# Separate slot pool for short-lived staging tiles, generator-interleaved residual, modulation and hidden-load stages, and a new split final normalisation

A Trainium2 kernel in Tile, reviewed for correctness before it was run.

## The reference

~~~python
import math
import jax
import jax.numpy as jnp
from jax import lax
import numpy as np
D_MODEL = 1024
BATCH = 1
SEQ = 2048
DEPTH = 1
GRID_W = 64
CTX_LEN = 256
N_MIXERS = 4
D_FF = 4 * D_MODEL
N_MOD = 6
EPS = 1e-6
CONV_W = 3
HG_HEAD_DIM = 128
HG_HEADS = D_MODEL // HG_HEAD_DIM
HG_CHUNK = 32
S5_GROUP = 16
S5_GROUPS = D_MODEL // S5_GROUP
S5_STATE = 64
S5_DT_MIN = 1e-3
S5_DT_MAX = 1e-1
NA_HEADS = 16
NA_HEAD_DIM = D_MODEL // NA_HEADS
NA_ROWS = 8
NA_COLS = 16
NA_STRIP = 2 * NA_COLS
kernel_name = 'hybrid_interleaved_dit_block'
def _layers_of(mixer):
    return len(range(mixer, DEPTH, N_MIXERS))
def rmsnorm(x, g):
    xf = x.astype(jnp.float32)
    y = xf * lax.rsqrt(jnp.mean(xf * xf, axis=-1, keepdims=True) + EPS)
    return (y * g.astype(jnp.float32)).astype(x.dtype)
def modulate(h, shift, scale):
    return h * (1 + scale) + shift
def squared_relu_mlp(h, w_in, w_out):
    return jnp.square(jax.nn.relu(h @ w_in)) @ w_out
def depthwise_conv3(u, w):
    return lax.conv_general_dilated(u, w.astype(u.dtype)[:, None, :], window_strides=(1,),
                                    padding=((1, 1),), dimension_numbers=('NWC', 'WIO', 'NWC'),
                                    feature_group_count=u.shape[-1])
def short_gated_conv(h, w_in, conv_w, w_out):
    b_gate, c_gate, v = jnp.split(h @ w_in, 3, axis=-1)
    return (b_gate * depthwise_conv3(c_gate * v, conv_w)) @ w_out
def gla_chunked(q, k, v, log_f, s0):
    bsz, seq, nh, dk = q.shape
    dv = v.shape[-1]
    nc = seq // HG_CHUNK
    def chunks(t):
        return t.reshape(bsz, nc, HG_CHUNK, nh, t.shape[-1]).transpose(1, 0, 3, 2, 4)
    qc, kc, vc = chunks(q.astype(jnp.float32)), chunks(k.astype(jnp.float32)), chunks(v)
    b = jnp.cumsum(chunks(log_f.astype(jnp.float32)), axis=3)
    b_mid = b[:, :, :, HG_CHUNK // 2 - 1:HG_CHUNK // 2]
    b_last = b[:, :, :, -1:]
    scores = jnp.einsum('nbhtk,nbhsk->nbhts', qc * jnp.exp(b - b_mid), kc * jnp.exp(b_mid - b))
    prefix = jnp.tril(jnp.ones((HG_CHUNK, HG_CHUNK), dtype=bool))
    o_intra = jnp.einsum('nbhts,nbhsv->nbhtv', jnp.where(prefix, scores, 0.0), vc)
    q_out = qc * jnp.exp(b)
    k_state = kc * jnp.exp(b_last - b)
    decay_chunk = jnp.exp(b_last[:, :, :, 0, :])
    def step(s, xs):
        q_o, k_s, v_s, a = xs
        o = jnp.einsum('bhtk,bhkv->bhtv', q_o, s)
        s = a[..., None] * s + jnp.einsum('bhtk,bhtv->bhkv', k_s, v_s)
        return s, o
    s_fin, o_inter = lax.scan(step, s0, (q_out, k_state, vc, decay_chunk))
    o = (o_intra + o_inter).transpose(1, 0, 3, 2, 4).reshape(bsz, seq, nh, dv)
    return o, s_fin
def hgrn2_mixer(h_ctx, h_lat, w_in, lower_bound, g_norm, w_out, ctx_out):
    bsz = h_lat.shape[0]
    s0 = jnp.zeros((bsz, HG_HEADS, HG_HEAD_DIM, HG_HEAD_DIM), jnp.float32)
    def heads(t):
        return t.reshape(*t.shape[:2], HG_HEADS, HG_HEAD_DIM)
    def forget(t):
        f = lower_bound + (1 - lower_bound) * jax.nn.sigmoid(t.astype(jnp.float32))
        return heads(1 - f), heads(jnp.log(f))
    def project(h):
        q, inp, gate, f_fwd, f_bwd = jnp.split(h @ w_in, 5, axis=-1)
        return heads(q), heads(inp), gate, forget(f_fwd), forget(f_bwd)
    def flip(t):
        return t[:, ::-1]
    qc, vc, gc, (kcf, lcf), (kcb, lcb) = project(h_ctx)
    ql, vl, gl, (klf, llf), (klb, llb) = project(h_lat)
    oc_f, st_f = gla_chunked(qc, kcf, vc, lcf, s0)
    ol_f, _ = gla_chunked(ql, klf, vl, llf, st_f)
    oc_b, st_b = gla_chunked(flip(qc), flip(kcb), flip(vc), flip(lcb), s0)
    ol_b, _ = gla_chunked(flip(ql), flip(klb), flip(vl), flip(llb), st_b)
    def readout(o, gate):
        o = rmsnorm(o, g_norm.reshape(HG_HEADS, HG_HEAD_DIM))
        o = o.reshape(*o.shape[:2], D_MODEL).astype(gate.dtype)
        return (o * jax.nn.silu(gate)) @ w_out
    y_lat = readout(ol_f + flip(ol_b), gl)
    y_ctx = readout(oc_f + flip(oc_b), gc) if ctx_out else None
    return y_ctx, y_lat
def s5_discretise(lam_re, lam_im, log_dt, b_re, b_im):
    lam_re = jnp.minimum(lam_re.astype(jnp.float32), -1e-4)
    lam_im = lam_im.astype(jnp.float32)
    dt = jnp.exp(log_dt.astype(jnp.float32))[:, None]
    mag = jnp.exp(lam_re * dt)
    a_re, a_im = mag * jnp.cos(lam_im * dt), mag * jnp.sin(lam_im * dt)
    den = lam_re * lam_re + lam_im * lam_im
    f_re = ((a_re - 1) * lam_re + a_im * lam_im) / den
    f_im = (a_im * lam_re - (a_re - 1) * lam_im) / den
    b_re, b_im = b_re.astype(jnp.float32), b_im.astype(jnp.float32)
    bb_re = f_re[..., None] * b_re - f_im[..., None] * b_im
    bb_im = f_re[..., None] * b_im + f_im[..., None] * b_re
    return a_re, a_im, bb_re, bb_im
def s5_scan(bu_re, bu_im, a_re, a_im, init, reverse):
    if init is not None:
        i_re, i_im = init
        first = -1 if reverse else 0
        bu_re = bu_re.at[:, first].add(a_re * i_re - a_im * i_im)
        bu_im = bu_im.at[:, first].add(a_re * i_im + a_im * i_re)
    seq = bu_re.shape[1]
    a_seq_re = jnp.broadcast_to(a_re, (1, seq) + a_re.shape)
    a_seq_im = jnp.broadcast_to(a_im, (1, seq) + a_im.shape)
    def combine(e1, e2):
        a1r, a1i, b1r, b1i = e1
        a2r, a2i, b2r, b2i = e2
        return (a2r * a1r - a2i * a1i, a2r * a1i + a2i * a1r,
                a2r * b1r - a2i * b1i + b2r, a2r * b1i + a2i * b1r + b2i)
    _, _, x_re, x_im = lax.associative_scan(combine, (a_seq_re, a_seq_im, bu_re, bu_im),
                                            axis=1, reverse=reverse)
    return x_re, x_im
def s5_mixer(h_ctx, h_lat, lam_re, lam_im, log_dt, b_re, b_im, c_re, c_im, d_skip, w_glu, ctx_out):
    def grouped(h):
        return h.reshape(*h.shape[:2], S5_GROUPS, S5_GROUP).astype(jnp.float32)
    u_c, u_l = grouped(h_ctx), grouped(h_lat)
    d = d_skip.reshape(S5_GROUPS, S5_GROUP).astype(jnp.float32)
    y_c, y_l = d * u_c, d * u_l
    for direction in range(2):
        reverse = direction == 1
        a_re, a_im, bb_re, bb_im = s5_discretise(lam_re[direction], lam_im[direction],
                                                 log_dt[direction], b_re, b_im)
        cr, ci = c_re[direction].astype(jnp.float32), c_im[direction].astype(jnp.float32)
        def drive(u):
            return (jnp.einsum('bsgc,gnc->bsgn', u, bb_re), jnp.einsum('bsgc,gnc->bsgn', u, bb_im))
        def readout(xr, xi):
            return jnp.einsum('bsgn,gcn->bsgc', xr, cr) - jnp.einsum('bsgn,gcn->bsgc', xi, ci)
        xc_re, xc_im = s5_scan(*drive(u_c), a_re, a_im, None, reverse)
        end = 0 if reverse else -1
        xl_re, xl_im = s5_scan(*drive(u_l), a_re, a_im, (xc_re[:, end], xc_im[:, end]), reverse)
        y_l = y_l + readout(xl_re, xl_im)
        if ctx_out:
            y_c = y_c + readout(xc_re, xc_im)
    def glu(y):
        z = jax.nn.gelu(y.reshape(*y.shape[:2], D_MODEL)).astype(w_glu.dtype)
        val, gate = jnp.split(z @ w_glu, 2, axis=-1)
        return val * jax.nn.sigmoid(gate)
    return (glu(y_c) if ctx_out else None), glu(y_l)
def neighbourhood_attention(h_ctx, h_lat, w_qkv, rpb, w_out, ctx_out):
    bsz, seq, _ = h_lat.shape
    rows = seq // GRID_W
    kr = min(NA_ROWS, rows)
    n_cb = GRID_W // NA_COLS
    n_loc = kr * NA_STRIP
    scale = NA_HEAD_DIM ** -0.5
    def heads(t):
        return t.reshape(*t.shape[:2], NA_HEADS, NA_HEAD_DIM)
    q_l, k_l, v_l = (heads(t) for t in jnp.split(h_lat @ w_qkv, 3, axis=-1))
    k_c, v_c = (heads(t) for t in jnp.split(h_ctx @ w_qkv[:, D_MODEL:], 2, axis=-1))
    r = jnp.arange(rows)
    key_rows = jnp.clip(r - kr // 2, 0, rows - kr)[:, None] + jnp.arange(kr)
    qcol = (jnp.arange(n_cb) * NA_COLS)[:, None] + jnp.arange(NA_COLS)
    key_cols = (jnp.clip(jnp.arange(n_cb) * NA_COLS - NA_COLS // 2, 0, GRID_W - NA_STRIP)[:, None]
                + jnp.arange(NA_STRIP))
    q_start = jnp.clip(qcol - NA_COLS // 2, 0, GRID_W - NA_COLS)[..., None]
    kcol = key_cols[:, None, :]
    in_win = jnp.tile((kcol >= q_start) & (kcol < q_start + NA_COLS), (1, 1, kr))
    dr = key_rows - r[:, None] + (NA_ROWS - 1)
    dc = jnp.clip(kcol - qcol[..., None], 1 - NA_COLS, NA_COLS - 1) + (NA_COLS - 1)
    bias = rpb[:, dr[:, None, None, :, None], dc[None, :, :, None, :]]
    bias = bias.reshape(NA_HEADS, rows, n_cb, NA_COLS, n_loc).astype(jnp.float32)
    def gather(t):
        g = t.reshape(bsz, rows, GRID_W, NA_HEADS, NA_HEAD_DIM)
        g = g[:, key_rows[:, None, :, None], key_cols[None, :, None, :]]
        return g.reshape(bsz, rows, n_cb, n_loc, NA_HEADS, NA_HEAD_DIM)
    q_b = q_l.reshape(bsz, rows, n_cb, NA_COLS, NA_HEADS, NA_HEAD_DIM)
    k_win, v_win = gather(k_l), gather(v_l)
    s_loc = jnp.einsum('brjqhd,brjkhd->bhrjqk', q_b, k_win).astype(jnp.float32) * scale + bias
    s_loc = jnp.where(in_win, s_loc, -jnp.inf)
    s_ctx = jnp.einsum('brjqhd,bkhd->bhrjqk', q_b, k_c).astype(jnp.float32) * scale
    p = jax.nn.softmax(jnp.concatenate([s_loc, s_ctx], axis=-1), axis=-1).astype(v_l.dtype)
    o = (jnp.einsum('bhrjqk,brjkhd->brjqhd', p[..., :n_loc], v_win)
         + jnp.einsum('bhrjqk,bkhd->brjqhd', p[..., n_loc:], v_c))
    y_lat = o.reshape(bsz, seq, D_MODEL) @ w_out
    y_ctx = None
    if ctx_out:
        q_c = heads(h_ctx @ w_qkv[:, :D_MODEL])
        s_cc = jnp.einsum('bqhd,bkhd->bhqk', q_c, k_c).astype(jnp.float32) * scale
        p_cc = jax.nn.softmax(s_cc, axis=-1).astype(v_c.dtype)
        o_c = jnp.einsum('bhqk,bkhd->bqhd', p_cc, v_c)
        y_ctx = o_c.reshape(bsz, h_ctx.shape[1], D_MODEL) @ w_out
    return y_ctx, y_lat
def setup_inputs(seed: int = 0) -> dict:
    key = jax.random.key(seed)
    keys = iter(jax.random.split(key, 32))
    f32 = jnp.float32
    def normal(shape, std):
        return jax.random.normal(next(keys), shape, f32) * std
    n_a, n_b, n_c, n_d = (_layers_of(m) for m in range(N_MIXERS))
    d = D_MODEL
    lam_shape = (n_c, 2, S5_GROUPS, S5_STATE)
    return {
        'x': normal((BATCH, SEQ, d), 1.0),
        'c': normal((BATCH, d), 1.0),
        'ctx': normal((BATCH, CTX_LEN, d), 1.0),
        'c_ctx': normal((d,), 1.0),
        'ada_w': normal((DEPTH, d, N_MOD * d), 0.5 * d ** -0.5),
        'ada_b': normal((DEPTH, N_MOD * d), 0.02),
        'norm_gains': 1.0 + normal((DEPTH, 4, d), 0.02),
        'mlp_w_in': normal((DEPTH, d, D_FF), d ** -0.5),
        'mlp_w_out': normal((DEPTH, D_FF, d), D_FF ** -0.5),
        'sc_w_in': normal((n_a, d, 3 * d), d ** -0.5),
        'sc_conv': normal((n_a, CONV_W, d), CONV_W ** -0.5),
        'sc_w_out': normal((n_a, d, d), d ** -0.5),
        'hg_w_in': normal((n_b, d, 5 * d), d ** -0.5),
        'hg_lower_bound': normal((DEPTH, d), 0.1),
        'hg_norm': 1.0 + normal((n_b, d), 0.02),
        'hg_w_out': normal((n_b, d, d), d ** -0.5),
        's5_lam_re': -0.5 + normal(lam_shape, 0.01),
        's5_lam_im': math.pi * jnp.arange(S5_STATE, dtype=f32) + normal(lam_shape, 0.01),
        's5_log_dt': jax.random.uniform(next(keys), (n_c, 2, S5_GROUPS), f32,
                                        math.log(S5_DT_MIN), math.log(S5_DT_MAX)),
        's5_b_re': normal((n_c, S5_GROUPS, S5_STATE, S5_GROUP), (2 * S5_GROUP) ** -0.5),
        's5_b_im': normal((n_c, S5_GROUPS, S5_STATE, S5_GROUP), (2 * S5_GROUP) ** -0.5),
        's5_c_re': normal((n_c, 2, S5_GROUPS, S5_GROUP, S5_STATE), (2 * S5_STATE) ** -0.5),
        's5_c_im': normal((n_c, 2, S5_GROUPS, S5_GROUP, S5_STATE), (2 * S5_STATE) ** -0.5),
        's5_d': normal((n_c, d), 1.0),
        's5_w_glu': normal((n_c, d, 2 * d), d ** -0.5),
        'na_w_qkv': normal((n_d, d, 3 * d), d ** -0.5),
        'na_rpb': normal((n_d, NA_HEADS, 2 * NA_ROWS - 1, 2 * NA_COLS - 1), 0.1),
        'na_w_out': normal((n_d, d, d), d ** -0.5),
    }
def reference(x, c, ctx, c_ctx, ada_w, ada_b, norm_gains, mlp_w_in, mlp_w_out,
              sc_w_in, sc_conv, sc_w_out, hg_w_in, hg_lower_bound, hg_norm, hg_w_out,
              s5_lam_re, s5_lam_im, s5_log_dt, s5_b_re, s5_b_im, s5_c_re, s5_c_im, s5_d, s5_w_glu,
              na_w_qkv, na_rpb, na_w_out):
    lb_all = jnp.cumsum(jax.nn.softmax(hg_lower_bound.astype(jnp.float32), axis=0), axis=0)
    lb_all = lb_all - lb_all[0]
    h_lat, h_ctx = x, ctx
    for i in range(DEPTH):
        kind, j = i % N_MIXERS, i // N_MIXERS
        ctx_out = i < DEPTH - 1
        mod_lat = [m[:, None, :] for m in jnp.split(jax.nn.silu(c) @ ada_w[i] + ada_b[i], N_MOD, axis=-1)]
        mod_ctx = jnp.split(jax.nn.silu(c_ctx) @ ada_w[i] + ada_b[i], N_MOD, axis=-1)
        g_pre, g_post, g_pre_ff, g_post_ff = norm_gains[i]
        a_lat = modulate(rmsnorm(h_lat, g_pre), mod_lat[0], mod_lat[1])
        a_ctx = modulate(rmsnorm(h_ctx, g_pre), mod_ctx[0], mod_ctx[1]) if (ctx_out or kind != 0) else None
        if kind == 0:
            y_lat = short_gated_conv(a_lat, sc_w_in[j], sc_conv[j], sc_w_out[j])
            y_ctx = short_gated_conv(a_ctx, sc_w_in[j], sc_conv[j], sc_w_out[j]) if ctx_out else None
        elif kind == 1:
            y_ctx, y_lat = hgrn2_mixer(a_ctx, a_lat, hg_w_in[j], lb_all[i], hg_norm[j], hg_w_out[j], ctx_out)
        elif kind == 2:
            y_ctx, y_lat = s5_mixer(a_ctx, a_lat, s5_lam_re[j], s5_lam_im[j], s5_log_dt[j], s5_b_re[j],
                                    s5_b_im[j], s5_c_re[j], s5_c_im[j], s5_d[j], s5_w_glu[j], ctx_out)
        else:
            y_ctx, y_lat = neighbourhood_attention(a_ctx, a_lat, na_w_qkv[j], na_rpb[j], na_w_out[j], ctx_out)
        h_lat = h_lat + mod_lat[2] * rmsnorm(y_lat.astype(h_lat.dtype), g_post)
        if ctx_out:
            h_ctx = h_ctx + mod_ctx[2] * rmsnorm(y_ctx.astype(h_ctx.dtype), g_post)
        f_lat = squared_relu_mlp(modulate(rmsnorm(h_lat, g_pre_ff), mod_lat[3], mod_lat[4]), mlp_w_in[i], mlp_w_out[i])
        h_lat = h_lat + mod_lat[5] * rmsnorm(f_lat.astype(h_lat.dtype), g_post_ff)
        if ctx_out:
            f_ctx = squared_relu_mlp(modulate(rmsnorm(h_ctx, g_pre_ff), mod_ctx[3], mod_ctx[4]), mlp_w_in[i], mlp_w_out[i])
            h_ctx = h_ctx + mod_ctx[5] * rmsnorm(f_ctx.astype(h_ctx.dtype), g_post_ff)
    return h_lat
_drawn_inputs = setup_inputs
def setup_inputs(seed=0):
    import zlib
    import numpy as np
    out = dict(_drawn_inputs(seed))
    spreads = {}
    factors = {'norm_gains': 3.828}
    for name, (base, spread) in spreads.items():
        noise = np.random.default_rng([zlib.crc32(name.encode()), seed]).standard_normal(out[name].shape)
        drawn = base * np.exp(spread * noise) if base else spread * noise
        out[name] = jnp.asarray(drawn.astype(out[name].dtype))
    for name, factor in factors.items():
        out[name] = (out[name] * factor).astype(out[name].dtype)
    return out
~~~

## The kernel before

This version passed the check below.

~~~python
from contextlib import ExitStack
import numpy as _np
import concourse.bass as bass
import concourse.tile as tile
from concourse import mybir
from concourse._compat import with_exitstack
F32 = mybir.dt.float32
F32R = mybir.dt.float32r
AF = mybir.ActivationFunctionType
ALU = mybir.AluOpType
P = 128
D = 1024
SEQ = 2048
DFF = 4096
KT = D // P
TB = 512
NB = SEQ // TB
KP = KT // 2
NS = NB // 2
NCH = DFF // D
EPS = 1e-6
PRODUCTS = (("a", "11", "11"), ("b", "S1", "T1"), ("a", "S2", "T2"), ("c", "12", "21"), ("a", "S3", "T3"),
            ("b", "S4", "22"), ("a", "22", "T4"))
TARGETS = ((0, 0, True), (1, 1, True), (0, 1, True), (0, 0, False), (1, 1, False), (0, 1, False), (1, 0, True))
@with_exitstack
def conv_block_kernel(ctx: ExitStack, tc: tile.TileContext, xt, c, cols, ada, w_first, w_sci, w_sco, w_in, w_out,
                      out):
    nc = tc.nc
    const = ctx.enter_context(tc.tile_pool(name="const", bufs=1))
    work = ctx.enter_context(tc.tile_pool(name="work", bufs=2))
    psum = ctx.enter_context(tc.tile_pool(name="psum", bufs=1, space=bass.MemoryType.PSUM))
    dram = ctx.enter_context(tc.tile_pool(name="dram", bufs=1, space=bass.MemoryType.DRAM))
    bufs = {"ts": 41, "wf": 4, "wr": 7}
    def sbuf(shape, dtype, tag, n, name):
        return work.tile(shape, dtype, tag=tag, bufs=n, name=name)
    def pair(name, tag="ts", dtype=F32):
        return sbuf([P, 2, TB], dtype, tag, bufs[tag], name)
    open_pairs = {}
    def half(kind, name):
        t = open_pairs.pop(kind, None)
        if t is not None:
            return t[:, 1]
        t = open_pairs[kind] = pair(name)
        return t[:, 0]
    def tmp_tile(name):
        return half("tmp", name)
    def stat_tile(name):
        return half("stat", name)
    def y_tiles(name):
        pairs = [pair(f"{name}_{i}") for i in range(KT // 2)]
        return [t[:, s] for t in pairs for s in range(2)]
    def load(src, name, tag="ts"):
        t = pair(name, tag)
        nc.sync.dma_start(t, src)
        return t
    def dram_pair(name):
        return dram.tile([P, 2, TB], F32, name=name)
    def halves(src, name, tag):
        hi, lo = pair(f"{name}_hi", tag, F32R), pair(f"{name}_lo", tag, F32R)
        split(hi, lo, src)
        return hi, lo
    def flat(t):
        return t.rearrange("p s n -> p (s n)")
    def acc_bank(name):
        return psum.tile([P, TB], F32, tag="acc", bufs=6, name=name)
    def tp_bank(name):
        return psum.tile([P, TB], F32, tag="tp", bufs=2, name=name)
    h_buf = [[dram_pair(f"hb{s}_{k}") for k in range(KT)] for s in range(NS)]
    r_buf = [dram_pair(f"rb{s}") for s in range(NS)]
    c_sb = flat(pair("c_sb"))
    nc.sync.dma_start(c_sb, bass.AP(tensor=c.tensor, offset=c.offset, ap=[[0, P], [1, D]]))
    xt0 = [load(xt[0, i], f"xt0_{i}") for i in range(KT // 2)]
    cols_sb = const.tile([P, 13, KT], F32, name="cols_sb")
    nc.sync.dma_start(cols_sb, cols)
    gain_sb, adab_sb, convw_sb = cols_sb[:, 0:4], cols_sb[:, 4:10], cols_sb[:, 10:13]
    onesf = const.tile([P, P], F32, name="onesf")
    nc.vector.memset(onesf, 1.0)
    zeros = tmp_tile("zeros")
    nc.vector.memset(zeros, 0.0)
    ones = const.tile([P, P], F32R, name="ones")
    nc.vector.tensor_copy(ones, onesf)
    silu = flat(pair("silu"))
    nc.scalar.activation(silu, c_sb, AF.Sigmoid)
    nc.vector.tensor_mul(silu, silu, c_sb)
    root_warm = const.tile([P, 1], F32, name="root_warm")
    nc.scalar.activation(root_warm, silu[:, 0:1], AF.Abs_reciprocal_sqrt)
    sb1 = const.tile([P, 2, KT], F32, name="sb1")
    nc.vector.tensor_scalar(sb1, adab_sb[:, 1:5:3, :], 1.0, None, op0=ALU.add)
    mods = const.tile([P, 6, KT], F32, name="mods")
    sh1, sc1, G2, sh2, sc2, G5 = (mods[:, m] for m in range(6))
    ucarry = const.tile([P, KT, 3], F32, name="ucarry")
    warm = acc_bank("warm")
    for i in range(5):
        nc.tensor.matmul(warm, onesf, zeros, start=True, stop=True)
    def split(dst_hi, dst_lo, src, eng=nc.vector):
        nc.scalar.copy(dst_hi, src)
        eng.tensor_sub(dst_lo, src, dst_hi.bitcast(F32))
    def load_weights(src, name, n=D, eng=nc.vector):
        raw, hi, lo = flat(pair(f"{name}_raw", "wf")), *(flat(pair(f"{name}_{x}", "wr", F32R)) for x in ("hi", "lo"))
        nc.sync.dma_start(raw[:, :n], src)
        split(hi[:, :n], lo[:, :n], raw[:, :n], eng)
        return hi, lo
    def terms(lhs, rhs):
        (lh, ll), (rh, rl) = lhs, rhs
        return (lh, rh), (lh, rl), (ll, rh)
    def mm3(ps, lhs, rhs, first, last):
        for i, (l, r) in enumerate(terms(lhs, rhs)):
            nc.tensor.matmul(ps, l, r, start=first and i == 0, stop=last and i == 2)
    def project(w, a, ps, ts=slice(0, TB)):
        for k in range(len(a)):
            s = slice(k * P, (k + 1) * P)
            mm3(ps, (w[0][:, s], w[1][:, s]), (a[k][0][:, ts], a[k][1][:, ts]), k == 0, k == len(a) - 1)
    class RootMean:
        def __init__(self, name, n=TB, apart=0, eng=nc.vector):
            self.name, self.n, self.acc, self.eps = name, n, None, EPS * D / P
            self.left, self.apart, self.eng = apart, None, eng
        def add(self, src):
            self.left -= 1
            sq = stat_tile(f"{self.name}_sq")[:, :self.n]
            nc.scalar.activation(sq, src, AF.Square)
            if self.left == 0:
                self.apart = sq
            elif self.acc is None:
                self.acc = sq
            elif self.eps:
                nc.vector.scalar_tensor_tensor(self.acc, sq, self.eps, self.acc, op0=ALU.add, op1=ALU.add)
                self.eps = 0
            else:
                self.eng.tensor_add(self.acc, self.acc, sq)
        def rows(self):
            name, n = self.name, self.n
            ps = tp_bank(f"{name}_ps")[:, :n]
            t = pair(f"{name}_parts", "ts", F32R)
            hi, lo = t[:, 0], t[:, 1]
            split(hi, lo, self.acc)
            nc.tensor.matmul(ps, ones, hi, start=True, stop=False)
            nc.tensor.matmul(ps, ones, lo, start=False, stop=True)
            return self.rows_of(ps)
        def sums(self):
            ps = tp_bank(f"{self.name}_ps")[:, :self.n]
            nc.tensor.matmul(ps, onesf, self.acc, start=True, stop=False)
            nc.tensor.matmul(ps, onesf, self.apart, start=False, stop=True)
            return ps
        def rows_of(self, ps):
            name, n = self.name, self.n
            v, c = stat_tile(f"{name}_v")[:, :n], stat_tile(f"{name}_c")[:, :n]
            nc.scalar.activation(c, ps, AF.Abs_reciprocal_sqrt, scale=1.0 / D)
            nc.vector.scalar_tensor_tensor(v, ps, -0.5 / D, c, op0=ALU.mult, op1=ALU.mult)
            nc.vector.tensor_mul(v, v, c)
            r = half("row", f"{name}_r")[:, :n]
            self.last = nc.vector.scalar_tensor_tensor(r, v, 1.5, c, op0=ALU.add, op1=ALU.mult)
            return r
    def scaled(src, k, r, sc, name):
        v = tmp_tile(f"{name}_v")
        return v, nc.vector.scalar_tensor_tensor(v, src, sc[:, k:k + 1], r, op0=ALU.mult, op1=ALU.mult).ins
    def shifted(v, k, sh, name):
        t = pair(f"{name}_parts", "ts", F32R)
        hi, lo = t[:, 0], t[:, 1]
        nc.scalar.activation(hi, v, AF.Identity, bias=sh[:, k:k + 1])
        nc.vector.scalar_tensor_tensor(lo, v, sh[:, k:k + 1], hi.bitcast(F32), op0=ALU.add, op1=ALU.subtract)
        return hi, lo
    def modulated(src, k, r, sc, sh, name):
        return shifted(scaled(src, k, r, sc, name)[0], k, sh, name)
    def mod_sum(m, j, t):
        nc.sync.dma_start(t, ada[m, j])
        nc.vector.scalar_tensor_tensor(t, t, 1.0, silu, op0=ALU.mult, op1=ALU.mult, accum_out=mods[:, m, j:j + 1])
    def mod_tile(j):
        for m in range(2):
            mod_sum(m, j, flat(pair(f"ada{j}_{m}")))
        s = slice(j, j + 1)
        nc.vector.tensor_add(sh1[:, s], sh1[:, s], adab_sb[:, 0, s])
        nc.vector.scalar_tensor_tensor(sc1[:, s], sc1[:, s], sb1[:, 0, s], gain_sb[:, 0, s], op0=ALU.add, op1=ALU.mult)
    def mod_rest(m):
        for j in range(KT):
            mod_sum(m, j, flat(pair(f"adar{m}_{j}", "wf")))
            yield
        d = mods[:, m]
        if m == 3:
            nc.vector.tensor_add(d, d, adab_sb[:, 3])
        elif m == 4:
            nc.vector.tensor_add(d, d, sb1[:, 1])
            nc.vector.tensor_mul(d, d, gain_sb[:, 2])
        else:
            nc.vector.tensor_add(d, d, adab_sb[:, m])
            nc.vector.tensor_mul(d, d, gain_sb[:, 1 if m == 2 else 3])
        yield
    gated, parts = {}, {}
    def gate_split(q, j):
        t = pair(f"gs{q}_{j}", "ts", F32R)
        gh, gl = t[:, 0], t[:, 1]
        split(gh, gl, gated.pop((q, j)))
        parts[q, j] = gh, gl
    def gate(q, j, pc, pv, pb):
        cs = tmp_tile(f"cs{q}_{j}")
        nc.scalar.copy(cs, pc)
        n = TB + 3
        u = sbuf([P, n], F32, "cu", 2, f"u{q}_{j}")
        b = sbuf([P, n], F32, "cb", 2, f"b{q}_{j}")
        if q == 0:
            nc.vector.memset(u[:, 0:2], 0.0)
        else:
            nc.vector.tensor_copy(u[:, 0:2], ucarry[:, j, 0:2])
            nc.vector.tensor_copy(b[:, 0:1], ucarry[:, j, 2:3])
        nc.vector.tensor_mul(u[:, 2:2 + TB], cs, pv)
        nc.scalar.copy(b[:, 1:1 + TB], pb)
        lo, hi = (1 if q == 0 else 0), TB
        if q == NB - 1:
            nc.vector.memset(u[:, 2 + TB:3 + TB], 0.0)
            hi = TB + 1
        else:
            nc.vector.tensor_copy(ucarry[:, j, 0:2], u[:, TB:TB + 2])
            nc.vector.tensor_copy(ucarry[:, j, 2:3], b[:, TB:TB + 1])
        t = sbuf([P, n], F32, "ct", 1, f"t{q}_{j}")
        nc.vector.tensor_scalar(t[:, lo:hi], u[:, lo + 1:hi + 1], convw_sb[:, 1, j:j + 1], None, op0=ALU.mult)
        nc.vector.scalar_tensor_tensor(t[:, lo:hi], u[:, lo:hi], convw_sb[:, 0, j:j + 1], t[:, lo:hi],
                                       op0=ALU.mult, op1=ALU.add)
        nc.vector.scalar_tensor_tensor(t[:, lo:hi], u[:, lo + 2:hi + 2], convw_sb[:, 2, j:j + 1], t[:, lo:hi],
                                       op0=ALU.mult, op1=ALU.add)
        if q > 0:
            nc.vector.tensor_mul(gated[q - 1, j][:, TB - 1:TB], t[:, 0:1], b[:, 0:1])
            gate_split(q - 1, j)
        if j % 2 == 0:
            t2 = pair(f"g{q}_{j}")
            gated[q, j], gated[q, j + 1] = t2[:, 0], t2[:, 1]
        g = gated[q, j]
        nc.vector.tensor_mul(g[:, 0:hi - 1], t[:, 1:hi], b[:, 1:hi])
    def conv_in(q, a, js=range(KT)):
        for j in js:
            ps = []
            for m in range(3):
                w = load_weights(w_sci[j, m], f"wc{q}_{j}_{m}")
                ps.append(acc_bank(f"c{q}_{j}_{m}"))
                project(w, a, ps[m])
            for _ in range(3):
                next(background, None)
            gate(q, j, *ps)
    def conv_out(q):
        g = [parts.pop((q, k)) for k in range(KT)]
        y, ssy = y_tiles(f"y{q}"), RootMean(f"ry{q}")
        for j in range(KT):
            w = load_weights(w_sco[j], f"wo{q}_{j}")
            ps = acc_bank(f"y{q}_{j}_ps")
            project(w, g, ps)
            nc.scalar.copy(y[j], ps)
            ssy.add(y[j])
        r = ssy.rows()
        ssh = RootMean(f"rh{q}")
        for i in range(KT // 2):
            xr = load(xt[q, i], f"xr{q}_{i}")
            for s in range(2):
                j = 2 * i + s
                nc.vector.scalar_tensor_tensor(y[j], y[j], G2[:, j:j + 1], r, op0=ALU.mult, op1=ALU.mult)
                nc.vector.tensor_add(xr[:, s], y[j], xr[:, s])
                ssh.add(xr[:, s])
                nc.gpsimd.dma_start(h_buf[q // 2][j][:, q % 2], xr[:, s])
        nc.gpsimd.dma_start(r_buf[q // 2][:, q % 2], ssh.rows())
    def m_of(s):
        r = load(r_buf[s], f"r2_{s}")
        res = []
        for k in range(KT):
            v = load(h_buf[s][k], f"hm{s}_{k}")
            hi, lo = pair(f"m{s}_{k}_hi", "ts", F32R), pair(f"m{s}_{k}_lo", "ts", F32R)
            nc.vector.scalar_tensor_tensor(v, v, sc2[:, k:k + 1], r, op0=ALU.mult, op1=ALU.mult)
            nc.scalar.activation(hi, v, AF.Identity, bias=sh2[:, k:k + 1])
            nc.vector.scalar_tensor_tensor(lo, v, sh2[:, k:k + 1], hi.bitcast(F32), op0=ALU.add, op1=ALU.subtract)
            res.append((hi, lo))
        return res
    h_store = [[[[dram_pair(f"hs{s}_{ch}_{kp}_{i}") for i in range(7)] for kp in range(KP)] for ch in range(NCH)]
               for s in range(NS)]
    def features(y, name, to):
        y0, y2, y3 = y
        y1 = pair(f"{name}_y1")
        nc.vector.tensor_sub(y1[:, 0], y0[:, 1], y0[:, 0])
        nc.vector.tensor_sub(y2[:, 1], y3[:, 0], y0[:, 1])
        nc.vector.tensor_sub(y1[:, 1], y3[:, 0], y1[:, 0])
        nc.vector.tensor_sub(y3[:, 1], y2[:, 0], y1[:, 1])
        t = pair(f"{name}_11", "ts", F32R)
        split(t[:, 0], t[:, 1], y0[:, 0])
        tiles = [t]
        for i, x in enumerate((y1, y2, y3)):
            tiles += halves(x, f"{name}_{i}", "ts")
        for i, t in enumerate(tiles):
            nc.sync.dma_start(to[i], t.bitcast(F32))
    def hidden(s, ch, kp, m):
        name = f"{s}_{ch}_{kp}"
        w = []
        for h in range(2):
            raw = load(w_in[ch, kp, :, 2 * h:2 * h + 2], f"wi{name}_{h}", "wf")
            w.append(halves(raw, f"wi{name}_{h}", "wr"))
        e = [pair(f"e{name}_{i}") for i in range(3)]
        for i in range(2):
            for q in range(2):
                ps = acc_bank(f"hid{name}_{i}_{q}")
                for k in range(KT):
                    cs = slice(k % KP * P, (k % KP + 1) * P)
                    mm3(ps, tuple(t[:, i, cs] for t in w[k // KP]), tuple(t[:, q] for t in m[k]), k == 0, k == KT - 1)
                nc.scalar.activation(e[0][:, q] if i == 0 else e[1 + q][:, 0], ps, AF.Relu)
        for t in (e[0], e[1][:, 0], e[2][:, 0]):
            nc.scalar.activation(t, t, AF.Square)
        features(e, f"h{name}", h_store[s][ch][kp])
    def one(res, name, t):
        res[name] = t[:, 0], t[:, 1]
    def two(res, names, tiles):
        for i, n in enumerate(names):
            res[n] = tuple(t[:, i] for t in tiles)
    def load_hidden(s, ch):
        tiles = [[None] * 7 for _ in range(KP)]
        for group in ((0,), (1, 2), (3, 4), (5, 6)):
            for kp in range(KP):
                for i in group:
                    t = tiles[kp][i] = pair(f"h{kp}_{i}", "ts", F32R)
                    nc.gpsimd.dma_start(t, h_store[s][ch][kp][i].bitcast(F32R))
        sets = []
        for x in tiles:
            res = {}
            one(res, "11", x[0])
            for i, names in enumerate((("T1", "T2"), ("21", "T3"), ("22", "T4"))):
                two(res, names, x[1 + 2 * i:3 + 2 * i])
            sets.append(res)
        return sets
    def lone(src, name, tag):
        t = pair(name, tag, F32R)
        split(t[:, 0], t[:, 1], src)
        return t
    WEIGHTS = ("11",), ("S1", "S2"), ("12", "22"), ("S3", "S4")
    def weights(src, name, res):
        x0, xa = (pair(f"{name}_x{i}", "wf") for i in range(2))
        nc.sync.dma_start(x0, src[:, 0:2])
        nc.sync.dma_start(xa, src[:, 2:4])
        yield
        tiles = [lone(x0[:, 0], f"{name}_11", "wr")]
        one(res, "11", tiles[0])
        yield
        xs = pair(f"{name}_xs", "wf")
        nc.vector.tensor_add(xs[:, 0], x0[:, 1], xa[:, 1])
        nc.vector.tensor_sub(xs[:, 1], xs[:, 0], x0[:, 0])
        tiles += halves(xs, f"{name}_s12", "wr")
        two(res, WEIGHTS[1], tiles[1:3])
        yield
        nc.vector.tensor_sub(xs[:, 0], x0[:, 0], x0[:, 1])
        nc.vector.tensor_sub(xs[:, 1], xa[:, 0], xs[:, 1])
        tiles += halves(xa, f"{name}_a2", "wr")
        two(res, WEIGHTS[2], tiles[3:5])
        yield
        tiles += halves(xs, f"{name}_s34", "wr")
        two(res, WEIGHTS[3], tiles[5:7])
        yield
    def product(a, b, e, name, add, between):
        banks = {}
        for m, ((bank, an, bn), (i, j, first)) in enumerate(zip(PRODUCTS, TARGETS)):
            new = bank not in banks
            if new:
                banks[bank] = psum.tile([P, TB], F32, tag="acc", bufs=6, name=f"{name}_{bank}")
            ps = banks[bank]
            for kp in range(KP):
                cs = slice(kp * P, (kp + 1) * P)
                (lh, ll), (rh, rl) = a[an], b[kp][bn]
                for n, (l, r) in enumerate(((lh, rh), (lh, rl), (ll, rh))):
                    nc.tensor.matmul(ps, l[:, cs], r, start=new and kp == 0 and n == 0,
                                     stop=kp == KP - 1 and n == 2, skip_group_check=True)
            dst = e[1 + j][:, 0] if i and len(e) == 3 else e[i][:, j]
            with tc.high_priority():
                if first and not add:
                    nc.scalar.copy(dst, ps)
                else:
                    nc.vector.tensor_add(dst, ps, dst)
            between(m)
    class PairRootMean:
        def __init__(self, name):
            self.name, self.acc, self.eps = name, None, EPS * D / P
        def add(self, x):
            sq = pair(f"{self.name}_sq")
            nc.scalar.activation(sq, x, AF.Square)
            if self.acc is None:
                self.acc = sq
            elif self.eps:
                nc.vector.scalar_tensor_tensor(self.acc, sq, self.eps, self.acc, op0=ALU.add, op1=ALU.add)
                self.eps = 0
            else:
                nc.vector.tensor_add(self.acc, self.acc, sq)
        def rows(self):
            r, v = pair(f"{self.name}_r"), pair(f"{self.name}_v")
            hi, lo = halves(self.acc, self.name, "ts")
            for i in range(2):
                ps = tp_bank(f"{self.name}_ps{i}")
                nc.tensor.matmul(ps, ones, hi[:, i], start=True, stop=False)
                nc.tensor.matmul(ps, ones, lo[:, i], start=False, stop=True)
                nc.scalar.activation(r[:, i], ps, AF.Abs_reciprocal_sqrt, scale=1.0 / D)
                nc.vector.scalar_tensor_tensor(v[:, i], ps, -0.5 / D, r[:, i], op0=ALU.mult, op1=ALU.mult)
                nc.vector.tensor_mul(v[:, i], v[:, i], r[:, i])
                nc.vector.scalar_tensor_tensor(r[:, i], v[:, i], 1.5, r[:, i], op0=ALU.add, op1=ALU.mult)
            return r
    f_buf = [dram_pair(f"fb{k}") for k in range(KT)]
    def finish(s, f, ss):
        r = ss.rows()
        for k in range(KT):
            h = load(h_buf[s][k], f"hr{s}_{k}")
            t = f[k] if s else load(f_buf[k], f"fr{k}")
            nc.vector.scalar_tensor_tensor(t, t, G5[:, k:k + 1], r, op0=ALU.mult, op1=ALU.mult)
            nc.vector.tensor_add(h, t, h)
            nc.sync.dma_start(out[s, k], h)
            yield
    def x_rows(q):
        ss = RootMean(f"rx{q}")
        for i in range(KT // 2):
            t = load(xt[q, i], f"xs{q}_{i}")
            for h in range(2):
                ss.add(t[:, h])
        return ss.rows()
    def a_of(q, r):
        res = []
        for i in range(KT // 2):
            t = load(xt[q, i], f"xt{q}_{i}")
            for h in range(2):
                k = 2 * i + h
                res.append(modulated(t[:, h], k, r, sc1, sh1, f"a{q}_{k}"))
        return res
    later = {}
    background = (s for m in (2, 3, 4, 5) for s in mod_rest(m))
    ps, ss = tp_bank("rx0_ps"), RootMean("rx0")
    for i in range(KT // 2):
        sq = [stat_tile(f"rx0_{i}_{h}") for h in range(2)]
        nc.scalar.activation(sq[0], xt0[i][:, 0], AF.Square)
        if i < KT // 2 - 1:
            nc.scalar.activation(sq[1], xt0[i][:, 1], AF.Square)
        else:
            nc.vector.tensor_mul(sq[1], xt0[i][:, 1], xt0[i][:, 1])
        nc.vector.scalar_tensor_tensor(sq[0], sq[1], ss.eps * 2 / KT, sq[0], op0=ALU.add, op1=ALU.add)
        nc.tensor.matmul(ps, onesf, sq[0], start=i == 0, stop=i == KT // 2 - 1)
    r = ss.rows_of(ps)
    a, ps, first = [], [acc_bank(f"c0_{i}") for i in range(6)], None
    for k in range(KT):
        with tc.issue_after(first) if k else ExitStack():
            mod_tile(k)
        v, ins = scaled(xt0[k // 2][:, k % 2], k, r, sc1, f"a0_{k}")
        first = first or ins
        a.append(shifted(v, k, sh1, f"a0_{k}"))
        w = load_weights(w_first[k], f"w0_{k}", 6 * P, nc.gpsimd)
        for t in range(3):
            for i in range(6):
                s = slice(i * P, (i + 1) * P)
                l, m = terms((w[0][:, s], w[1][:, s]), a[k])[t]
                nc.tensor.matmul(ps[i], l, m, start=k == 0 and t == 0, stop=k == KT - 1 and t == 2)
    for j in range(2):
        gate(0, j, *ps[3 * j:3 * j + 3])
    conv_in(0, a, range(2, 5))
    r = x_rows(1)
    conv_in(0, a, range(5, 7))
    a1 = a_of(1, r)
    conv_in(0, a, range(7, 8))
    for q in range(1, NB):
        a = a1
        conv_in(q, a, range(4))
        if q < NB - 1:
            r = x_rows(q + 1)
        conv_in(q, a, range(4, 8))
        if q < NB - 1:
            a1 = a_of(q + 1, r)
        else:
            for j in range(KT):
                gate_split(q, j)
            later["m"] = m_of(0)
        for _ in background:
            pass
        conv_out(q - 1)
    conv_out(NB - 1)
    def run_makers(makers, i, then):
        def between(m):
            if m == 1 and then:
                then()
            if m in (1, 3, 5, 6):
                next(makers[i + 1], None)
            if m == 5:
                next(makers[i + 2], None)
        return between
    rest = iter(())
    for s in range(NS):
        for ch in range(NCH):
            for kp in range(KP):
                if s and (ch, kp) == (0, 2):
                    rest = finish(0, f, ss)
                hidden(s, ch, kp, later["m"])
                if (ch, kp) > (1, 0):
                    next(rest, None)
        for _ in rest:
            pass
        units = [(ch, jp) for ch in range(NCH) for jp in range(KP)]
        ws = [{} for _ in units]
        makers = [weights(w_out[jp, ch], f"wf{s}_{ch}_{jp}", w) for (ch, jp), w in zip(units, ws)] + [iter(())] * 2
        for _ in range(5):
            next(makers[0])
        next(makers[1])
        later["h"] = load_hidden(s, 0)
        f, ss = [pair(f"f{s}_{j}") for j in range(KT)], PairRootMean(f"rf{s}")
        def fetch():
            if ch < NCH - 1:
                later["h"] = load_hidden(s, ch + 1)
            elif s < NS - 1:
                later["m"] = m_of(s + 1)
        for i, (ch, jp) in enumerate(units):
            h = later["h"]
            js = jp, jp + KP
            e = [f[j] for j in js]
            product(ws[i], h, e, f"f{s}_{ch}_{jp}", ch > 0, run_makers(makers, i, fetch if jp == KP - 1 else None))
            if ch == NCH - 1:
                for j in js:
                    ss.add(f[j])
                    if s == 0:
                        nc.sync.dma_start(f_buf[j], f[j])
    for _ in finish(NS - 1, f, ss):
        pass
_INS = ["xt", "c", "cols", "ada", "w_first", "w_sci", "w_sco", "w_in", "w_out"]
def _layout(i):
    sci = i["sc_w_in"][0].reshape(KT, P, 3, KT, P)[:, :, [1, 2, 0]]
    return {
        "xt": i["x"][0].T.reshape(KT // 2, 2, P, NB, TB).transpose(3, 0, 2, 1, 4),
        "c": i["c"],
        "cols": _np.concatenate([i["norm_gains"][0], i["ada_b"][0].reshape(6, D), i["sc_conv"][0]])
                   .reshape(13, KT, P).transpose(2, 0, 1),
        "ada": i["ada_w"][0].T.reshape(6, KT, P, D),
        "w_first": sci[:, :, :, :2].transpose(0, 1, 3, 2, 4).reshape(KT, P, 6 * P),
        "w_sci": sci.transpose(3, 2, 1, 0, 4).reshape(KT, 3, P, D),
        "w_sco": i["sc_w_out"][0].reshape(KT, P, KT, P).transpose(2, 1, 0, 3).reshape(KT, P, D),
        "w_in": i["mlp_w_in"][0].reshape(2, KP, P, NCH, 2, KP, P).transpose(3, 5, 2, 0, 4, 1, 6)
                 .reshape(NCH, KP, P, 4, TB),
        "w_out": i["mlp_w_out"][0].reshape(NCH, 2, KP, P, 2, KP, P).transpose(5, 0, 3, 1, 4, 2, 6)
                  .reshape(KP, NCH, P, 4, TB),
    }
def kernel(**inputs):
    import concourse.bacc as _bacc
    import concourse.tile as _tile
    from concourse.bass_utils import run_bass_kernel_spmd as _run
    nc = _bacc.Bacc("TRN2", target_bir_lowering=False, num_devices=1, dynamic_dma_scratch_size=1024)
    laid = _layout({k: _np.asarray(v) for k, v in inputs.items()
                    if k in ("x", "c", "ada_w", "ada_b", "norm_gains", "mlp_w_in", "mlp_w_out", "sc_w_in", "sc_conv",
                             "sc_w_out")})
    arrays, args = {}, []
    for name in _INS:
        a = _np.ascontiguousarray(laid[name])
        arrays[f"in_{name}_dram"] = a
        args.append(nc.dram_tensor(f"in_{name}_dram", a.shape, F32, kind="ExternalInput").ap())
    args.append(nc.dram_tensor("out_0_dram", (NS, KT, P, 2, TB), F32, kind="ExternalOutput").ap())
    with _tile.TileContext(nc, schedule_with_timeline_sim=True) as tc:
        conv_block_kernel(tc, *args)
    r = _run(nc, [arrays], core_ids=[0])
    y = _np.asarray(r.results[0]["out_0_dram"])
    return y.transpose(0, 3, 4, 1, 2).reshape(1, SEQ, D)
~~~

## The change

The change moves short-lived staging tiles out of the 41-slot "ts" tag into a four-slot "x" tag, so that prefetched loads no longer compete with long-lived operands. Residual, modulation and hidden-load steps become generators, so their work is issued between the matmuls of neighbouring stages. The last output block gets its own tail. There the row sums are finished with fp32 matmuls, and the final scaling and addition are shared between the Vector engine and GpSimd, half by half.

~~~diff
--- before.py
+++ after.py
@@ -29,9 +29,9 @@
     const = ctx.enter_context(tc.tile_pool(name="const", bufs=1))
     work = ctx.enter_context(tc.tile_pool(name="work", bufs=2))
     psum = ctx.enter_context(tc.tile_pool(name="psum", bufs=1, space=bass.MemoryType.PSUM))
     dram = ctx.enter_context(tc.tile_pool(name="dram", bufs=1, space=bass.MemoryType.DRAM))
-    bufs = {"ts": 41, "wf": 4, "wr": 7}
+    bufs = {"ts": 37, "x": 4, "wf": 4, "wr": 7}
     def sbuf(shape, dtype, tag, n, name):
         return work.tile(shape, dtype, tag=tag, bufs=n, name=name)
     def pair(name, tag="ts", dtype=F32):
         return sbuf([P, 2, TB], dtype, tag, bufs[tag], name)
@@ -68,9 +68,9 @@
     h_buf = [[dram_pair(f"hb{s}_{k}") for k in range(KT)] for s in range(NS)]
     r_buf = [dram_pair(f"rb{s}") for s in range(NS)]
     c_sb = flat(pair("c_sb"))
     nc.sync.dma_start(c_sb, bass.AP(tensor=c.tensor, offset=c.offset, ap=[[0, P], [1, D]]))
-    xt0 = [load(xt[0, i], f"xt0_{i}") for i in range(KT // 2)]
+    xt0 = [load(xt[0, i], f"xt0_{i}", "x") for i in range(KT // 2)]
     cols_sb = const.tile([P, 13, KT], F32, name="cols_sb")
     nc.sync.dma_start(cols_sb, cols)
     gain_sb, adab_sb, convw_sb = cols_sb[:, 0:4], cols_sb[:, 4:10], cols_sb[:, 10:13]
     onesf = const.tile([P, P], F32, name="onesf")
@@ -233,44 +233,57 @@
                 project(w, a, ps[m])
             for _ in range(3):
                 next(background, None)
             gate(q, j, *ps)
-    def conv_out(q):
+    def conv_out(q, beside=iter(()), every=1):
         g = [parts.pop((q, k)) for k in range(KT)]
         y, ssy = y_tiles(f"y{q}"), RootMean(f"ry{q}")
         for j in range(KT):
             w = load_weights(w_sco[j], f"wo{q}_{j}")
             ps = acc_bank(f"y{q}_{j}_ps")
             project(w, g, ps)
-            nc.scalar.copy(y[j], ps)
+            with tc.high_priority():
+                nc.scalar.copy(y[j], ps)
             ssy.add(y[j])
+            if j % every == every - 1:
+                next(beside, None)
+        return residual(q, y, ssy)
+    def residual(q, y, ssy):
         r = ssy.rows()
+        yield
         ssh = RootMean(f"rh{q}")
         for i in range(KT // 2):
-            xr = load(xt[q, i], f"xr{q}_{i}")
+            xr = load(xt[q, i], f"xr{q}_{i}", "x")
             for s in range(2):
                 j = 2 * i + s
                 nc.vector.scalar_tensor_tensor(y[j], y[j], G2[:, j:j + 1], r, op0=ALU.mult, op1=ALU.mult)
                 nc.vector.tensor_add(xr[:, s], y[j], xr[:, s])
                 ssh.add(xr[:, s])
                 nc.gpsimd.dma_start(h_buf[q // 2][j][:, q % 2], xr[:, s])
+            yield
         nc.gpsimd.dma_start(r_buf[q // 2][:, q % 2], ssh.rows())
-    def m_of(s):
+    def m_of(s, res):
         r = load(r_buf[s], f"r2_{s}")
-        res = []
+        late = None
         for k in range(KT):
-            v = load(h_buf[s][k], f"hm{s}_{k}")
+            v = load(h_buf[s][k], f"hm{s}_{k}", "x")
             hi, lo = pair(f"m{s}_{k}_hi", "ts", F32R), pair(f"m{s}_{k}_lo", "ts", F32R)
             nc.vector.scalar_tensor_tensor(v, v, sc2[:, k:k + 1], r, op0=ALU.mult, op1=ALU.mult)
             nc.scalar.activation(hi, v, AF.Identity, bias=sh2[:, k:k + 1])
-            nc.vector.scalar_tensor_tensor(lo, v, sh2[:, k:k + 1], hi.bitcast(F32), op0=ALU.add, op1=ALU.subtract)
+            if late:
+                low_part(*late)
+            late = lo, v, k, hi
             res.append((hi, lo))
-        return res
+            if k == KT - 1:
+                low_part(*late)
+            yield
+    def low_part(lo, v, k, hi):
+        nc.vector.scalar_tensor_tensor(lo, v, sh2[:, k:k + 1], hi.bitcast(F32), op0=ALU.add, op1=ALU.subtract)
     h_store = [[[[dram_pair(f"hs{s}_{ch}_{kp}_{i}") for i in range(7)] for kp in range(KP)] for ch in range(NCH)]
                for s in range(NS)]
     def features(y, name, to):
         y0, y2, y3 = y
-        y1 = pair(f"{name}_y1")
+        y1 = pair(f"{name}_y1", "x")
         nc.vector.tensor_sub(y1[:, 0], y0[:, 1], y0[:, 0])
         nc.vector.tensor_sub(y2[:, 1], y3[:, 0], y0[:, 1])
         nc.vector.tensor_sub(y1[:, 1], y3[:, 0], y1[:, 0])
         nc.vector.tensor_sub(y3[:, 1], y2[:, 0], y1[:, 1])
@@ -302,23 +315,22 @@
         res[name] = t[:, 0], t[:, 1]
     def two(res, names, tiles):
         for i, n in enumerate(names):
             res[n] = tuple(t[:, i] for t in tiles)
-    def load_hidden(s, ch):
-        tiles = [[None] * 7 for _ in range(KP)]
-        for group in ((0,), (1, 2), (3, 4), (5, 6)):
+    def load_hidden(s, ch, sets):
+        sets += [{} for _ in range(KP)]
+        for group, names in (((0,), "11"), ((1, 2), ("T1", "T2")), ((3, 4), ("21", "T3")), ((5, 6), ("22", "T4"))):
             for kp in range(KP):
+                tiles = []
                 for i in group:
-                    t = tiles[kp][i] = pair(f"h{kp}_{i}", "ts", F32R)
+                    t = pair(f"h{kp}_{i}", "ts", F32R)
                     nc.gpsimd.dma_start(t, h_store[s][ch][kp][i].bitcast(F32R))
-        sets = []
-        for x in tiles:
-            res = {}
-            one(res, "11", x[0])
-            for i, names in enumerate((("T1", "T2"), ("21", "T3"), ("22", "T4"))):
-                two(res, names, x[1 + 2 * i:3 + 2 * i])
-            sets.append(res)
-        return sets
+                    tiles.append(t)
+                if len(group) == 1:
+                    one(sets[kp], names, tiles[0])
+                else:
+                    two(sets[kp], names, tiles)
+            yield
     def lone(src, name, tag):
         t = pair(name, tag, F32R)
         split(t[:, 0], t[:, 1], src)
         return t
@@ -368,9 +380,9 @@
     class PairRootMean:
         def __init__(self, name):
             self.name, self.acc, self.eps = name, None, EPS * D / P
         def add(self, x):
-            sq = pair(f"{self.name}_sq")
+            sq = pair(f"{self.name}_sq", "x")
             nc.scalar.activation(sq, x, AF.Square)
             if self.acc is None:
                 self.acc = sq
             elif self.eps:
@@ -389,33 +401,74 @@
                 nc.vector.scalar_tensor_tensor(v[:, i], ps, -0.5 / D, r[:, i], op0=ALU.mult, op1=ALU.mult)
                 nc.vector.tensor_mul(v[:, i], v[:, i], r[:, i])
                 nc.vector.scalar_tensor_tensor(r[:, i], v[:, i], 1.5, r[:, i], op0=ALU.add, op1=ALU.mult)
             return r
+    def last(f, js, ss):
+        s, ts = NS - 1, 5
+        h = [load(h_buf[s][k], f"hl_{k}") for k in range(KT)]
+        parts = [ss.acc] + [pair(f"sl_{j}", "x") for j in js]
+        r, v = pair("rl_r"), pair("rl_v")
+        gain = [pair(f"gl_{k}") for k in range(ts, KT)]
+        order = [k for k in range(KT) if k not in js] + list(js)
+        shared, own = order[:KT - ts], order[KT - ts:]
+        for i in range(2):
+            for j, t in zip(js, parts[1:]):
+                nc.scalar.activation(t[:, i], f[j][:, i], AF.Square)
+            ps = tp_bank(f"rl_ps{i}")
+            for n, t in enumerate(parts):
+                nc.tensor.matmul(ps, onesf, t[:, i], start=n == 0, stop=n == len(parts) - 1)
+            nc.scalar.activation(r[:, i], ps, AF.Abs_reciprocal_sqrt, scale=1.0 / D)
+            nc.vector.scalar_tensor_tensor(v[:, i], ps, -0.5 / D, r[:, i], op0=ALU.mult, op1=ALU.mult)
+            nc.vector.tensor_mul(v[:, i], v[:, i], r[:, i])
+            nc.vector.scalar_tensor_tensor(r[:, i], v[:, i], 1.5, r[:, i], op0=ALU.add, op1=ALU.mult)
+        for t, k in zip(gain, shared):
+            nc.scalar.activation(t, f[k], AF.Identity, scale=G5[:, k:k + 1])
+        with tc.manual_schedule(engines={mybir.EngineType.DVE, mybir.EngineType.Pool}):
+            for i in range(2):
+                for t, k in zip(gain, shared):
+                    nc.gpsimd.tensor_mul(t[:, i], t[:, i], r[:, i])
+                    nc.gpsimd.tensor_add(h[k][:, i], t[:, i], h[k][:, i])
+                    nc.scalar.dma_start(out[s, k, :, i], h[k][:, i])
+                for k in own:
+                    nc.vector.scalar_tensor_tensor(f[k][:, i], f[k][:, i], G5[:, k:k + 1], r[:, i], op0=ALU.mult,
+                                                   op1=ALU.mult)
+                    nc.vector.tensor_add(h[k][:, i], f[k][:, i], h[k][:, i])
+                    nc.sync.dma_start(out[s, k, :, i], h[k][:, i])
     f_buf = [dram_pair(f"fb{k}") for k in range(KT)]
     def finish(s, f, ss):
         r = ss.rows()
         for k in range(KT):
-            h = load(h_buf[s][k], f"hr{s}_{k}")
-            t = f[k] if s else load(f_buf[k], f"fr{k}")
+            h = load(h_buf[s][k], f"hr{s}_{k}", "x")
+            t = f[k] if s else load(f_buf[k], f"fr{k}", "x")
             nc.vector.scalar_tensor_tensor(t, t, G5[:, k:k + 1], r, op0=ALU.mult, op1=ALU.mult)
             nc.vector.tensor_add(h, t, h)
             nc.sync.dma_start(out[s, k], h)
             yield
     def x_rows(q):
         ss = RootMean(f"rx{q}")
         for i in range(KT // 2):
-            t = load(xt[q, i], f"xs{q}_{i}")
+            t = load(xt[q, i], f"xs{q}_{i}", "x")
             for h in range(2):
                 ss.add(t[:, h])
         return ss.rows()
     def a_of(q, r):
         res = []
         for i in range(KT // 2):
-            t = load(xt[q, i], f"xt{q}_{i}")
+            t = load(xt[q, i], f"xt{q}_{i}", "x")
             for h in range(2):
                 k = 2 * i + h
                 res.append(modulated(t[:, h], k, r, sc1, sh1, f"a{q}_{k}"))
         return res
+    def alternate(*its):
+        its = list(its)
+        while its:
+            it = its.pop(0)
+            try:
+                next(it)
+            except StopIteration:
+                continue
+            its.append(it)
+            yield
     later = {}
     background = (s for m in (2, 3, 4, 5) for s in mod_rest(m))
     ps, ss = tp_bank("rx0_ps"), RootMean("rx0")
     for i in range(KT // 2):
@@ -458,30 +511,38 @@
             a1 = a_of(q + 1, r)
         else:
             for j in range(KT):
                 gate_split(q, j)
-            later["m"] = m_of(0)
         for _ in background:
             pass
-        conv_out(q - 1)
-    conv_out(NB - 1)
-    def run_makers(makers, i, then):
+        if q < NB - 1:
+            for _ in conv_out(q - 1):
+                pass
+    later["m"] = []
+    beside = m_of(0, later["m"])
+    rest = conv_out(NB - 2, beside, 2)
+    beside = alternate(rest, beside)
+    rest = conv_out(NB - 1, beside)
+    for _ in beside:
+        pass
+    def run_makers(makers, i, then, loading):
         def between(m):
+            if m in (0, 1):
+                next(loading, None)
             if m == 1 and then:
                 then()
             if m in (1, 3, 5, 6):
                 next(makers[i + 1], None)
             if m == 5:
                 next(makers[i + 2], None)
         return between
-    rest = iter(())
     for s in range(NS):
         for ch in range(NCH):
             for kp in range(KP):
                 if s and (ch, kp) == (0, 2):
                     rest = finish(0, f, ss)
                 hidden(s, ch, kp, later["m"])
-                if (ch, kp) > (1, 0):
+                if (ch, kp) > (0, 0):
                     next(rest, None)
         for _ in rest:
             pass
         units = [(ch, jp) for ch in range(NCH) for jp in range(KP)]
@@ -489,27 +550,36 @@
         makers = [weights(w_out[jp, ch], f"wf{s}_{ch}_{jp}", w) for (ch, jp), w in zip(units, ws)] + [iter(())] * 2
         for _ in range(5):
             next(makers[0])
         next(makers[1])
-        later["h"] = load_hidden(s, 0)
+        later["h"] = []
+        loading = load_hidden(s, 0, later["h"])
+        next(loading)
+        next(loading)
         f, ss = [pair(f"f{s}_{j}") for j in range(KT)], PairRootMean(f"rf{s}")
         def fetch():
             if ch < NCH - 1:
-                later["h"] = load_hidden(s, ch + 1)
+                later["h"] = []
+                for _ in load_hidden(s, ch + 1, later["h"]):
+                    pass
             elif s < NS - 1:
-                later["m"] = m_of(s + 1)
+                later["m"] = []
+                for _ in m_of(s + 1, later["m"]):
+                    pass
         for i, (ch, jp) in enumerate(units):
             h = later["h"]
             js = jp, jp + KP
             e = [f[j] for j in js]
-            product(ws[i], h, e, f"f{s}_{ch}_{jp}", ch > 0, run_makers(makers, i, fetch if jp == KP - 1 else None))
+            product(ws[i], h, e, f"f{s}_{ch}_{jp}", ch > 0, run_makers(makers, i, fetch if jp == KP - 1 else None, loading))
             if ch == NCH - 1:
                 for j in js:
-                    ss.add(f[j])
                     if s == 0:
+                        ss.add(f[j])
                         nc.sync.dma_start(f_buf[j], f[j])
-    for _ in finish(NS - 1, f, ss):
-        pass
+                    elif jp < KP - 1:
+                        ss.add(f[j])
+                if s and jp == KP - 1:
+                    last(f, js, ss)
 _INS = ["xt", "c", "cols", "ada", "w_first", "w_sci", "w_sco", "w_in", "w_out"]
 def _layout(i):
     sci = i["sc_w_in"][0].reshape(KT, P, 3, KT, P)[:, :, [1, 2, 0]]
     return {
~~~

## The check

The check is the build for the chip, then a run in the instruction-level simulator with its race detector on. The run must end, and the outputs must be finite and agree with the reference within bounds. The ways it can end:

A. it passes
B. a data race: two accesses to the same memory (SBUF, PSUM or DRAM) that nothing orders, a PSUM bank conflict among them
C. a semaphore race: a wait that different increments can meet, or an increment or clear that is not ordered with a wait and can change what the wait sees
D. deadlock or hang: instructions wait on each other for ever, whether the build finds the cycle, the simulator stops, or the run times out
E. NaN or inf turns up in an output or on the way
F. wrong values: finite, but they differ from the reference by more than the check allows
G. a read of memory that was never written or still holds another tile's data, or an access out of bounds
H. the build refuses the kernel: no space, an operand or instruction that the hardware rules do not allow, or a check of the builder such as low-precision accumulation
I. the chip stops the program with an error

## The review, before the run

**Space.** `"ts": 37, "x": 4` replaces 41. The total stays at 52 pairs of 4 KiB, so the SBUF footprint does not change.

**"ts" slots, convolution phase.**
- At the end of `conv_out(2)` the live set is 16 gate parts, 4 `y2`, 8 `m`, `r2` and about 2 stat pairs, roughly 31.
- In `conv_out(3)`, `alternate` issues rows, m4, i0, m5, i1, m6, i2, m7. At j=7 that gives 16 `m`, 8 parts, 4 `y3`, 1 `y2`, `r2`, a row pair and about 3 stat pairs, roughly 34. This fits in 37.
- In `hidden(0, …)` with `residual(3)` beside it: 16 `m`, 3 `e`, 7 feature tiles, up to 4 `y3`, and row and stat pairs. That is about 33.

**"ts" slots, product phase (tightest).**
- A hidden chunk is 28 tiles and `f` is 8, so 36 of 37 slots are used.
- `fetch` at jp=3, m=1 asks for 28 more, or 17 for `m_of(1)`, before products 2 to 6 appear in the code.
- Product 0 has freed the four "11" tiles. T1/T2 free after product 2, 21/T3 after product 4, 22/T4 after product 6.
- Those products need only weights, PSUM banks and `f` tiles that come earlier in the code. `f[3]` and `f[7]` are first written before `between(1)` even when ch=0.
- The blocked loads therefore do not hold up what frees them. The old version relied on the same reordering.

**"x" slots.**
- `xt0` fills all four and is done before `x_rows(1)`.
- `m_of` keeps at most two `v` tiles because of `late`; `residual` adds one `xr`.
- The `PairRootMean` accumulator holds one slot from s=0 until `finish` runs `rows()` at (0,2) of s=1. The other three serve `hm`, `y1` and `sq`.
- `finish` takes two per step after the accumulator is free.
- `last` holds `ss.acc`, `sl_3` and `sl_7`, three in all.

**Generators.**
- `conv_out` has no `yield`; it runs at once and returns `residual`. Both early calls iterate it fully.
- `residual(2)` is drained by `for _ in beside`.
- `residual(3)` needs six resumptions and gets them at (0,1) to (1,2), with `for _ in rest` behind. `h_buf[1]` and `r_buf[1]` are therefore written before `m_of(1)`.
- `m_of(0)` reads rows from q=0 and q=1, both complete.
- `low_part` for k=7 is issued before its `yield`, so every `lo` is written.
- `load_hidden` has "11", T1 and T2 before unit 0. `between(0)` brings 21/T3 and `between(1)` brings 22/T4, ahead of products 3 and 5. `sets +=` extends the list that `later["h"]` already names. `fetch` binds a new list, so the running product keeps the old one.

**Final tail.**
- Six `ss.add` calls cover all tiles except 3 and 7, which enter as `parts`. Eps is added once, on the second add.
- `shared` is [0,1,2] and `own` is [4,5,6,3,7]: eight outputs, each once. `gain` has three tiles.
- `out[s, k, :, i]` and `h[k][:, i]` are both [128, 512], and the two halves are disjoint.
- GpSimd touches only SBUF. Each Vector instruction has at most one PSUM input, within the rule on the Trainium skill's "PSUM — Partial Sum Buffer" page.
- fp32 ones with an fp32 moving operand already appear in the `rx0` sums.
- Both halves of every tile read here are written first.

**PSUM.** The "acc" and "tp" tags are unchanged. `high_priority` around the `y[j]` copy changes only priority, and the product evacuations already use it.

**Numerics.** Only association changes: fp32 sums in place of split sums. No precision is lost.

**Least trusted.** The least certain place is `tc.manual_schedule(engines={DVE, Pool})`, which is new here. Its body first-writes no tile, its Pool chain does not depend on its Vector chain, and the Vector chain does not depend on Pool. Keeping code order on both engines therefore cannot form a cycle. The next least certain is the single spare "ts" slot.

A 82%, B 3%, C 1%, D 6%, E 1%, F 2%, G 1%, H 4%, I 0%.

Forecast: A

## The result

The version passed the check. It also gave the right result on a Trainium2 chip.

## An earlier try

An earlier version of this change produced NaN or inf:

~~~text
NonfiniteError: rb1_83 has 65536 nan elements, 50%
~~~

From that version to this one:

~~~diff
--- before.py
+++ after.py
@@ -520,7 +520,8 @@
     later["m"] = []
     beside = m_of(0, later["m"])
     rest = conv_out(NB - 2, beside, 2)
-    rest = conv_out(NB - 1, alternate(beside, rest))
+    beside = alternate(rest, beside)
+    rest = conv_out(NB - 1, beside)
     for _ in beside:
         pass
     def run_makers(makers, i, then, loading):
~~~

## Why

**The residual for q=2 must run to its end.** `conv_out` contains no `yield`, so the call runs its matmuls at once and returns the generator `residual`. That generator yields five times: once after `ssy.rows()` and once per `i`. Its sixth resumption executes `nc.gpsimd.dma_start(r_buf[q // 2][:, q % 2], ssh.rows())`.

`conv_out(NB - 2, beside, 2)` resumes `m_of(0)` at j=1, 3, 5 and 7, which makes m0 to m3. `conv_out(NB - 1, beside)` then resumes the alternation eight times: rows, m4, i0, m5, i1, m6, i2, m7. Of `residual(2)`, i3 and the `r_buf` store remain.

`beside` is now bound to `alternate(rest, beside)`, so `for _ in beside:` runs i3, meets the end of `m_of`, and then runs the store.

**The earlier try decides this place.** There the alternation was an unnamed argument, `alternate(beside, rest)`, and `beside` still named `m_of(0)`. `rest` was rebound to `residual(3)`. Eight resumptions gave each generator four, and the drain loop resumed only `m_of(0)`, so `residual(2)` was abandoned after i2.

`r_buf[1][:, 0]` was then never written. That is 128 × 512 = 65536 elements, half of a [128, 2, 512] tile, and the tool reported `rb1_83 has 65536 nan elements, 50%`. The same count leaves half 0 of `h_buf[1][6]` and `h_buf[1][7]` unwritten, which the message does not mention.

The repair also swapped the arguments. By the same count the swap alone would still leave four resumptions each, so binding the drained name is what matters. Neither half of the repair was run separately.

**The residual for q=3.** `if (ch, kp) > (0, 0): next(rest, None)` gives its six resumptions at (0,1) to (1,2), and `for _ in rest:` stands behind. Both halves of `r_buf[1]` are therefore issued before `m_of(1)`, which `fetch` calls at ch=3, jp=3. Tile then orders the stores before the loads.

**The hidden loads.** Two `next(loading)` calls bring "11" and T1/T2 before unit 0. `if m in (0, 1): next(loading, None)` brings 21/T3 and 22/T4 before products 3 and 5. With one call fewer at the start, "22" would be missing from the dictionary at product 5, a Python error (not run). `later["h"] = []` binds a new list, so the running unit keeps its own through `h`.

**Slots.** During a product 28 hidden tiles and 8 of `f` use 36 of 37 "ts" slots. The prefetch waits for tiles that products of the same unit release (the "11" tiles after product 0, the rest after products 2, 4 and 6), and the products after it in the code need nothing from it. In "x", `late` keeps two `v` tiles at a time and the accumulator `ss.acc` keeps one. The pass shows that no deadlock arises with these counts; it does not show how much room is left.

**The final tail.** Six `ss.add` calls plus `parts` for tiles 3 and 7 cover eight tiles, and `shared` and `own` cover eight outputs once each. Inside `manual_schedule` the Pool and Vector chains work on different `h`, `gain` and `f` tiles, and both read a finished `r`. The run does not show whether another order inside that block would also hold.

## On a chip

The version also gave the right result on a Trainium2 chip, so for these inputs no numerical question is left open by the simulator. What stays open is a slip like the earlier one: the simulator marks never-written memory with NaN, and nothing shown says what a chip would have read from the unwritten half of `r_buf[1]`.

## The review in hindsight

The forecast was right. The step that the earlier try bears on was "`residual(2)` is drained by `for _ in beside`", which holds because `beside` had been rebound to the alternation before the loop.

The review stated that line without its count. It had listed "rows, m4, i0, m5, i1, m6, i2, m7" under slots, but did not draw from it that i3 and the `r_buf` store depend wholly on the drain loop. Nor did it say which generator the name `beside` held at that point, which is exactly where the earlier try went wrong.

The pass does not refute its ranking of doubts. It gave the least trust to `tc.manual_schedule` and the spare "ts" slot, and 1% to E; the one place shown to have failed, in the earlier version, was the hand-over of generators, which this version has right. A half-written `r_buf` would have been the natural suspicion to work out with numbers, and the code closes it in two lines.

## What to carry to other kernels

When straight-line stages become generators, count the yields of each one and the resumptions it gets, and look for what runs only after the last yield, such as a final store. Check what each drained name is bound to at the drain loop: draining one member of an interleaved pair does not finish the other. In the simulator an abandoned store into a buffer that nothing else wrote can show up as NaN there. The share of NaN tells how much was never written; the count of resumptions tells which part, and the message need not name every buffer concerned.
